# A change to a kernel

A Trainium2 kernel in Tile. Each change is traced through the code before it is run; then its result is given, and at the end why.

## The inputs

From the reference program:

~~~python
D_MODEL = 1024
BATCH = 1
SEQ = 1024
DEPTH = 2
N_A_LAYERS = DEPTH // 2
N_B_LAYERS = DEPTH - N_A_LAYERS
M_EXPAND = 2
M_D_INNER = M_EXPAND * D_MODEL
M_HEADDIM = 64
M_HEADS = M_D_INNER // M_HEADDIM
M_GROUPS = 4
M_D_STATE = 128
M_D_CONV = 4
M_CHUNK = 128
M_CONV_DIM = M_D_INNER + 2 * M_GROUPS * M_D_STATE
M_IN_DIM = 2 * M_D_INNER + 2 * M_GROUPS * M_D_STATE + M_HEADS
SB_HEAD_DIM = 64
SB_HEADS = D_MODEL // SB_HEAD_DIM
SB_WIDTH = SB_HEADS * SB_HEAD_DIM
SB_BLOCK = 128
EPS = 1e-6
kernel_name = 'yoco_mamba2_stickbreaking_adaln'
_drawn_inputs = setup_inputs
def setup_inputs(seed: int = 0) -> dict:
    key = jax.random.key(seed)
    ks = jax.random.split(key, 24)
    f32 = jnp.float32
    def nrm(k, shape, fan_in, mult=1.0):
        return jax.random.normal(k, shape, f32) * (mult * fan_in ** -0.5)
    def gain(k, shape):
        return 1.0 + 0.05 * jax.random.normal(k, shape, f32)
    def small(k, shape):
        return 0.01 * jax.random.normal(k, shape, f32)
    x = jax.random.normal(ks[0], (BATCH, SEQ, D_MODEL), f32)
    c = jax.random.normal(ks[1], (BATCH, D_MODEL), f32)
    ada_w = nrm(ks[2], (DEPTH, D_MODEL, 3 * D_MODEL), D_MODEL, 0.5)
    ada_b = small(ks[3], (DEPTH, 3 * D_MODEL))
    norm_g = gain(ks[4], (DEPTH, D_MODEL))
    m_in_w = nrm(ks[5], (N_A_LAYERS, D_MODEL, M_IN_DIM), D_MODEL)
    m_conv_w = nrm(ks[6], (N_A_LAYERS, M_D_CONV, M_CONV_DIM), M_D_CONV)
    m_conv_b = small(ks[7], (N_A_LAYERS, M_CONV_DIM))
    dt0 = jnp.exp(jax.random.uniform(ks[8], (N_A_LAYERS, M_HEADS), f32,
                                     np.log(1e-3).astype(np.float32), np.log(1e-1).astype(np.float32)))
    m_dt_bias = dt0 + jnp.log(-jnp.expm1(-dt0))
    m_a_log = jnp.log(jax.random.uniform(ks[9], (N_A_LAYERS, M_HEADS), f32, 1.0, 16.0))
    m_d = 1.0 + 0.1 * jax.random.normal(ks[10], (N_A_LAYERS, M_HEADS), f32)
    m_norm_g = gain(ks[11], (N_A_LAYERS, M_D_INNER))
    m_out_w = nrm(ks[12], (N_A_LAYERS, M_D_INNER, D_MODEL), M_D_INNER)
    kv_ada_w = nrm(ks[13], (D_MODEL, 2 * D_MODEL), D_MODEL, 0.5)
    kv_ada_b = small(ks[14], (2 * D_MODEL,))
    kv_norm_g = gain(ks[15], (D_MODEL,))
    kv_w = nrm(ks[16], (D_MODEL, 2 * SB_WIDTH), D_MODEL)
    sb_in_w = nrm(ks[17], (N_B_LAYERS, D_MODEL, 2 * SB_WIDTH), D_MODEL)
    sb_out_w = nrm(ks[18], (N_B_LAYERS, SB_WIDTH, D_MODEL), SB_WIDTH)
    final_g = gain(ks[19], (D_MODEL,))
    return {'x': x, 'c': c, 'ada_w': ada_w, 'ada_b': ada_b, 'norm_g': norm_g,
            'm_in_w': m_in_w, 'm_conv_w': m_conv_w, 'm_conv_b': m_conv_b,
            'm_dt_bias': m_dt_bias, 'm_a_log': m_a_log, 'm_d': m_d,
            'm_norm_g': m_norm_g, 'm_out_w': m_out_w,
            'kv_ada_w': kv_ada_w, 'kv_ada_b': kv_ada_b, 'kv_norm_g': kv_norm_g, 'kv_w': kv_w,
            'sb_in_w': sb_in_w, 'sb_out_w': sb_out_w, 'final_g': final_g}
def setup_inputs(seed=0):
    import zlib
    import numpy as np
    out = dict(_drawn_inputs(seed))
    spreads = {}
    factors = {'ada_b': 4.536,
     'm_conv_b': 8.0,
     'm_d': 2.99,
     'm_norm_g': 3.998,
     'kv_ada_b': 8.0,
     'kv_norm_g': 7.829}
    for name, (base, spread) in spreads.items():
        noise = np.random.default_rng([zlib.crc32(name.encode()), seed]).standard_normal(out[name].shape)
        drawn = base * np.exp(spread * noise) if base else spread * noise
        out[name] = __import__('jax').numpy.asarray(drawn.astype(out[name].dtype))
    for name, factor in factors.items():
        out[name] = (out[name] * factor).astype(out[name].dtype)
    return out
~~~

## The kernel

This version passes the check below. Parts that the changes do not touch are left out, as marked.

~~~python
from contextlib import ExitStack
import numpy as np
import concourse.bacc as _bacc
import concourse.bass as bass
import concourse.tile as _tile
from concourse import mybir
from concourse._compat import with_exitstack
from concourse.bass_utils import run_bass_kernel_spmd as _run
from concourse.masks import make_identity
F32 = mybir.dt.float32
F32R = mybir.dt.float32r
AF = mybir.ActivationFunctionType
ALU = mybir.AluOpType
PSUM = bass.MemoryType.PSUM
DRAM = bass.MemoryType.DRAM
P = 128
D = 1024
T = 1024
ND = D // P
NH = 2
HT = T // NH
DI = 2048
G = 4
HPG = 8
NC_ = T // P
CPH = HT // P
EPS = 1e-6
LAG = 3
AVD = 1
NPRE = 5
ADAP = 4
VEC = {}
_o = 0
for _n, _w in (("b_sh0", 8), ("b_sc0", 8), ("b_ga0", 8), ("b_kvsh", 8), ("b_kvsc", 8),
               ("b_sh1", 8), ("b_sc1", 8), ("b_ga1", 8), ("g0", 8), ("g1", 8), ("gkv", 8),
               ("gfin", 8), ("gm", 16), ("cw", 96), ("cb", 24), ("dsk", 16), ("dtb", 32),
               ("alog", 32)):
    VEC[_n] = (_o, _w)
    _o += _w
NV = _o
def f(ap):
    return ap.bitcast(F32)
@with_exitstack
def tile_trunk(ctx, tc, xT, c, vec, ada0, adar, wxbc, wwave, wdt, wz, wmo, wk, wv, wq, wqz, wso, out):
    nc = tc.nc
    V, S, Q, E, Y = nc.vector, nc.scalar, nc.gpsimd, nc.tensor, nc.sync
    def pool(es, name, bufs=1, **kw):
        return es.enter_context(tc.tile_pool(name=name, bufs=bufs, reuse_waits="tile", **kw))
    const = pool(ctx, "const")
    ident = const.tile([P, P], F32, name="ident")
    make_identity(nc, ident)
    ones = const.tile([P, P], F32, name="ones")
    Q.memset(ones, 1.0)
    epsb = const.tile([P, 1], F32, name="epsb")
    Q.memset(epsb, EPS)
    vt = const.tile([P, NV], F32, name="vt")
    def vv(n, i=None, m=1):
        o, w = VEC[n]
        if i is None:
            return vt[:, o:o + w]
        return vt[:, o + i:o + i + m]
    c_d = tc.dram_tile([8, P], F32, name="c_d")
    xs_d = [tc.dram_tile([6, P, T], F32, name=f"xs_d{g}") for g in range(G)]
    ac_d = tc.dram_tile([NC_ * 32, P], F32, name="ac_d")
    ea_d = tc.dram_tile([NC_ * 32, P], F32, name="ea_d")
    ys_d = [[tc.dram_tile([4, P, HT], F32, name=f"ys_d{g}_{hf}") for hf in range(NH)] for g in range(G)]
    x1_d = [[tc.dram_tile([P, HT], F32, name=f"x1_d{d}_{hf}") for hf in range(NH)] for d in range(ND)]
    kh_d = [tc.dram_tile([P, T], F32, name=f"kh_d{p}") for p in range(8)]
    kl_d = [tc.dram_tile([P, T], F32, name=f"kl_d{p}") for p in range(8)]
    vs_d = [tc.dram_tile([4, P, 8, 256], F32, name=f"vs_d{c}") for c in range(2)]
    gs_d = [[tc.dram_tile([P, HT], F32, name=f"gs_d{p}_{hf}") for hf in range(NH)] for p in range(8)]
    mod = const.tile([P, 8, 8], F32, name="mod")
    SH0, SC0, GA0, KSH, KSC, SH1, SC1, GA1 = range(8)
    act = pool(ctx, "act", bufs=32)
    pmm = pool(ctx, "pmm", bufs=2, space=PSUM)
    wp = {}
    def weight_pools(es, n, nr, nw):
        wp["r"] = pool(es, f"wraw{n}", bufs=nr)
        wp["h"] = pool(es, f"whp{n}", bufs=nw)
        wp["l"] = pool(es, f"wlp{n}", bufs=nw)
    esw = ctx.enter_context(ExitStack())
    weight_pools(esw, 0, 2, 2)
    esy = esw.enter_context(ExitStack())
    pdt = pool(esy, "pdtv")
    dtv, wdv, acv, eev, nac = [pdt.tile([P, NC_, 32], F32, name=n)
                               for n in ("dtv", "wdv", "acv", "eev", "nac")]
    def xi(m):
        return (m // 4, m % 4) if m < 16 else (m % 4, 4 + (m - 16) // 4)
    def act_tile(name):
        return act.tile([P, HT], F32R, tag="a", name=name)
    def mm_tile(name):
        return pmm.tile([P, HT], F32, tag="mm", name=name)
    def load_w(src, name, shape=(8, P), parts=1, pin=False):
        r = wp["r"].tile([P, *shape], F32, tag="r", name="r" + name)
        Y.dma_start(out=r, in_=src)
        h = wp["h"].tile([P, *shape], F32R, tag="h", name="h" + name)
        l = wp["l"].tile([P, *shape], F32R, tag="l", name="l" + name)
        n = shape[0] // parts
        for i in range(0, shape[0], n):
            cp = S.copy(h[:, i:i + n, :], r[:, i:i + n, :])
            if pin:
                tc.keep_in_program_order(cp)
            V.tensor_tensor(out=l[:, i:i + n, :], in0=r[:, i:i + n, :], in1=f(h[:, i:i + n, :]),
                            op=ALU.subtract)
        return h, l
    def mm3(ps, wh, wl, xh, xl, first, last):
        E.matmul(ps, wh, xh, start=first, stop=False)
        E.matmul(ps, wh, xl, start=False, stop=False)
        E.matmul(ps, wl, xh, start=False, stop=last)
    def mm3r(ps, xh, xl, wh, wl, first, last):
        E.matmul(ps, xh, wh, start=first, stop=False)
        E.matmul(ps, xh, wl, start=False, stop=False)
        E.matmul(ps, xl, wh, start=False, stop=last)
    def inv_rms(ps, r, t, n):
        S.activation(r, ps, AF.Ln, bias=epsb, scale=1.0 / n)
        S.activation(r, r, AF.Exp, scale=-0.5)
        refine(ps, r, t, n)
    def refine(ps, r, t, n):
        V.scalar_tensor_tensor(out=t, in0=r, scalar=-0.5 / n, in1=r, op0=ALU.mult, op1=ALU.mult)
        V.scalar_tensor_tensor(out=t, in0=ps, scalar=n * EPS, in1=t, op0=ALU.add, op1=ALU.mult)
        V.scalar_tensor_tensor(out=r, in0=t, scalar=1.5, in1=r, op0=ALU.add, op1=ALU.mult)
    def modulate(tp, x, rb, s, b, hi, lo, name):
        hx = tp.tile([P, HT], F32, tag="hx", name="hx" + name)
        V.scalar_tensor_tensor(out=hx, in0=x, scalar=s, in1=rb, op0=ALU.mult, op1=ALU.mult)
        S.activation(hi, hx, AF.Identity, bias=b)
        V.scalar_tensor_tensor(out=lo, in0=hx, scalar=b, in1=f(hi), op0=ALU.add, op1=ALU.subtract)
    h0 = [[None] * NH for _ in range(ND)]
    with ExitStack() as es:
        pp = pool(es, "pp1", bufs=3, space=PSUM)
        pcr = pool(es, "pcr")
        crow = pcr.tile([P, D], F32, name="crow")
        c8 = pcr.tile([8, P], F32, name="c8")
        Y.dma_start(out=c8, in_=c)
        S.activation(c8, c8, AF.Silu)
        tc.keep_in_program_order(S.preload_act_table_set("natural_log_exp_and_others"))
        tri = pcr.tile([P, P], F32, name="tri")
        Q.affine_select(out=tri, in_=ones, pattern=[[1, P]], compare_op=ALU.is_ge, fill=0.0, base=0,
                        channel_multiplier=-1)
        es0 = es.enter_context(ExitStack())
        px = pool(es0, "px")
        tp = pool(es0, "tp1", bufs=2)
        pada = pool(es0, "pada0", bufs=2)
        ET = mybir.EngineType
        ms = es0.enter_context(ExitStack())
        ms.enter_context(tc.manual_schedule(engines={ET.PE, ET.Activation, ET.Pool, ET.DVE}))
        xt = [[px.tile([P, HT], F32, name=f"x{d}_{hf}") for hf in range(NH)] for d in range(ND)]
        def load_x(hf, ds):
            for d in ds:
                Y.dma_start(out=xt[d][hf], in_=xT[d, :, hf * HT:(hf + 1) * HT])
        load_x(0, range(4))
        Y.dma_start(out=c_d, in_=c8)
        load_x(0, range(4, ND))
        Y.dma_start(out=crow, in_=c_d.rearrange("j p -> (j p)").partition_broadcast(P))
        NW = 3
        a0s, wws = [], []
        for d in range(ND):
            a0 = pada.tile([P, 2, D], F32, tag="a0", name=f"a0_{d}", bufs=4)
            Y.dma_start(out=a0, in_=ada0[d])
            ww = pada.tile([P, NW, P], F32, tag="ww", name=f"ww{d}", bufs=3)
            Y.dma_start(out=ww, in_=wwave[d])
            a0s.append(a0)
            wws.append(ww)
            if d == 0:
                Y.dma_start(out=vt, in_=vec)
                load_x(1, range(ND))
        rbs = [px.tile([P, HT], F32, name=f"rbx{hf}") for hf in range(NH)]
        whl = {}
        sps = [mm_tile(f"ssx{hf}") for hf in range(NH)]
        sqp = {}
        def squares(hf, *ds):
            for d in ds:
                sq = [tp.tile([P, HT], F32, tag="sq", name=f"sq{d}_{hf}_{i}", bufs=6) for i in range(2)]
                for i in range(2):
                    S.activation(sq[i], xt[d + i][hf], AF.Square)
                sqp[d, hf] = sq
        def square_add(hf, *ds):
            for d in ds:
                V.tensor_tensor(out=sqp[d, hf][0], in0=sqp[d, hf][0], in1=sqp[d, hf][1], op=ALU.add)
        def square_sum(hf, *ds):
            for d in ds:
                E.matmul(sps[hf], ones, sqp[d, hf][0], start=d == 0, stop=d == ND - 2)
        def rms(hf):
            inv_rms(sps[hf], rbs[hf], tp.tile([P, HT], F32, tag="rt", name=f"rt{hf}"), D)
        def gemv(d):
            for i, m in enumerate((SH0, SC0)):
                a = a0s[d][:, i, :]
                V.scalar_tensor_tensor(out=a, in0=a, scalar=1.0, in1=crow, op0=ALU.mult, op1=ALU.mult,
                                       accum_out=mod[:, m, d:d + 1])
        def split_w(d, eng):
            wh = pada.tile([P, NW, P], F32R, tag="wwh", name=f"wwh{d}", bufs=4)
            wl = pada.tile([P, NW, P], F32R, tag="wwl", name=f"wwl{d}", bufs=4)
            S.copy(wh, wws[d])
            eng.tensor_tensor(out=wl, in0=wws[d], in1=f(wh), op=ALU.subtract)
            whl[d] = wh, wl
        def load_dt():
            raw = wp["r"].tile([P, 8, 32], F32, tag="r", name="rdt")
            Y.dma_start(out=raw, in_=wdt)
            wd = wp["h"].tile([P, 8, 64], F32R, tag="h", name="hdt")
            S.copy(wd[:, :, 0:32], raw)
            V.tensor_tensor(out=wd[:, :, 32:64], in0=raw, in1=f(wd[:, :, 0:32]), op=ALU.subtract)
            return wd
        def bias(d):
            S.activation(mod[:, SC0, d:d + 1], mod[:, SC0, d:d + 1], AF.Identity, scale=vv("g0", d),
                         bias=vv("b_sc0", d))
            S.activation(mod[:, SH0, d:d + 1], mod[:, SH0, d:d + 1], AF.Identity, bias=vv("b_sh0", d))
        def scaled(d, hf):
            Q.tensor_tensor(out=xt[d][hf], in0=xt[d][hf], in1=rbs[hf], op=ALU.mult)
        hxs = {}
        def high(d, hf):
            hx = tp.tile([P, HT], F32, tag="hx", name=f"hx0_{d}_{hf}", bufs=3)
            S.activation(hx, xt[d][hf], AF.Identity, bias=mod[:, SH0, d:d + 1],
                         scale=mod[:, SC0, d:d + 1])
            h0[d][hf] = (act_tile(f"h0h{d}_{hf}"), act_tile(f"h0l{d}_{hf}"))
            S.copy(h0[d][hf][0], hx)
            hxs[d, hf] = hx
        def low(d, hf):
            hi, lo = h0[d][hf]
            V.tensor_tensor(out=lo, in0=hxs.pop((d, hf)), in1=f(hi), op=ALU.subtract)
        def wave_mm(d, hf):
            for m in range(NW):
                mm3(wave[m][:, hf * HT:(hf + 1) * HT], whl[d][0][:, m, :], whl[d][1][:, m, :],
                    *h0[d][hf], d == 0, d == ND - 1)
        wave = [pp.tile([P, T], F32, tag="pr", name=f"prw{m}") for m in range(NW)]
# ... lines 224 to 230 left out
        V.scalar_tensor_tensor(out=vv("b_sc0"), in0=vv("b_sc0"), scalar=1.0, in1=vv("g0"), op0=ALU.add,
                               op1=ALU.mult)
# ... lines 233 to 284 left out
        def conv(m, ps):
            ac = pc.tile([P, T], F32, tag="cv", name=f"cv{m}")
            S.activation(ac, ps, AF.Identity, bias=vv("cb", m), scale=vv("cw", m * 4 + 3))
            for i in range(1, 4):
                V.scalar_tensor_tensor(out=ac[:, i:], in0=ps[:, :T - i], scalar=vv("cw", m * 4 + 3 - i),
                                       in1=ac[:, i:], op0=ALU.mult, op1=ALU.add)
            sv = pc.tile([P, T], F32, tag="sv", name=f"sv{m}")
            S.activation(sv, ac, AF.Silu)
            Y.dma_start(out=xs_d[xi(m)[0]][xi(m)[1]], in_=sv)
        def ada_rest(i):
            dst = mod[:, (GA0, KSH, KSC, SH1, SC1, GA1)[i], :]
            for d in range(ND):
                r = pada.tile([P, D], F32, tag="ar", name=f"ar{i}_{d}", bufs=3)
                Y.dma_start(out=r, in_=adar[i, d])
                if d % ADAP == ADAP - 1:
                    Q.tensor_tensor(out=r, in0=r, in1=crow, op=ALU.mult)
                    S.activation(r, r, AF.Identity, accum_out=dst[:, d:d + 1])
                else:
                    V.scalar_tensor_tensor(out=r, in0=r, scalar=1.0, in1=crow, op0=ALU.mult,
                                           op1=ALU.mult, accum_out=dst[:, d:d + 1])
            bn, gn = ((GA0, "b_ga0", None), (KSH, "b_kvsh", None), (KSC, "b_kvsc", "gkv"),
                      (SH1, "b_sh1", None), (SC1, "b_sc1", "g1"), (GA1, "b_ga1", None))[i][1:]
            if gn is None:
                V.tensor_tensor(out=dst, in0=dst, in1=vv(bn), op=ALU.add)
            else:
                V.scalar_tensor_tensor(out=dst, in0=dst, scalar=1.0, in1=vv(bn), op0=ALU.add,
                                       op1=ALU.add)
                V.tensor_tensor(out=dst, in0=dst, in1=vv(gn), op=ALU.mult)
        def do_dt():
            sb = px.tile([64, T], F32, tag="sq", name="dtsb")
# ... lines 315 to 325 left out
            def tl(n):
                return px.tile(sh, F32, tag="dt" + n, name="dt" + n)
# ... lines 328 to 339 left out
            V.tensor_tensor(out=z2, in0=e, in1=e, op=ALU.mult)
            V.tensor_scalar(out=q, in0=z2, scalar1=1.0 / 17, scalar2=None, op0=ALU.mult)
            for n in (15, 13, 11, 9, 7, 5, 3):
                V.scalar_tensor_tensor(out=q, in0=q, scalar=1.0 / n, in1=z2, op0=ALU.add, op1=ALU.mult)
            V.scalar_tensor_tensor(out=q, in0=q, scalar=1.0, in1=e, op0=ALU.add, op1=ALU.mult)
            V.tensor_scalar(out=u, in0=u, scalar1=0.0, scalar2=None, op0=ALU.max)
            V.scalar_tensor_tensor(out=dtv, in0=q, scalar=2.0, in1=u, op0=ALU.mult, op1=ALU.add)
            an = px.tile([P, 32], F32, name="an")
            S.activation(an, vv("alog"), AF.Exp)
            a = tl("a")
            V.scalar_tensor_tensor(out=a, in0=dtv, scalar=-1.0, in1=an.unsqueeze(1).to_broadcast(sh),
                                   op0=ALU.mult, op1=ALU.mult)
            pa = mm_tile("pacum")
            a2 = a.rearrange("p c h -> p (c h)")
            E.matmul(pa[:, 0:256], tri, a2, start=True, stop=True)
            E.matmul(pa[:, 256:512], ones, a2, start=True, stop=True)
            V.tensor_copy(acv.rearrange("p c h -> p (c h)"), pa[:, 0:256])
            V.tensor_tensor(out=a2, in0=pa[:, 256:512], in1=acv.rearrange("p c h -> p (c h)"),
                            op=ALU.subtract)
            S.activation(eev.rearrange("p c h -> p (c h)"), pa[:, 256:512], AF.Exp)
            S.activation(a, a, AF.Exp)
            V.tensor_tensor(out=wdv, in0=a, in1=dtv, op=ALU.mult)
            V.tensor_scalar(out=nac, in0=acv, scalar1=-1.0, scalar2=None, op0=ALU.mult)
            pt2 = mm_tile("ptac")
            act2 = px.tile([P, 2, P], F32, name="act2")
            eat2 = px.tile([P, 2, P], F32, name="eat2")
            for i in range(2):
                E.transpose(pt2[:, i * P:(i + 1) * P],
                            acv.rearrange("p c h -> p (c h)")[:, i * P:(i + 1) * P], ident)
            V.tensor_copy(act2.rearrange("p a b -> p (a b)"), pt2[:, 0:256])
            S.activation(eat2.rearrange("p a b -> p (a b)"), pt2[:, 0:256], AF.Exp)
# ... lines 371 to 377 left out
        for m in range(NW):
            raw = pc.tile([P, T], F32, tag="rw", name=f"rw{m}", bufs=2)
            S.copy(raw, wave[m])
            conv(m, raw)
        for n, m in enumerate(todo):
            wh, wl = wnext if n == 0 else load_w(wxbc[m], f"x{m}")
            ps = pp.tile([P, T], F32, tag="pr", name=f"pr{m}")
            for k in range(ND):
                for hf in range(NH):
                    mm3(ps[:, hf * HT:(hf + 1) * HT], wh[:, k, :], wl[:, k, :], *h0[k][hf],
                        k == 0, k == ND - 1)
            conv(m, ps)
            if n >= 3 and n % 3 == 0 and n // 3 <= 6:
                ada_rest(n // 3 - 1)
    pyr = pool(esy, "pyr", bufs=3)
    pxa = pool(esy, "pxa")
    with ExitStack() as es:
        ms = es.enter_context(ExitStack())
        ms.enter_context(tc.manual_schedule(engines={mybir.EngineType.PE}))
        py = pool(es, "p2y", bufs=2)
        pst = pool(es, "p2s")
        pq = pool(es, "p2q", bufs=2)
        pw = pool(es, "p2w", bufs=2)
        ppt = pool(es, "p2t", space=PSUM)
        def zproj(g, hf, j, dst):
            wh, wl = load_w(wz[4 * g + j], f"z{g}_{hf}_{j}")
            ps = mm_tile(f"pz{g}_{hf}_{j}")
            for k in range(ND):
                mm3(ps, wh[:, k, :], wl[:, k, :], *h0[k][hf], k == 0, k == ND - 1)
                if k == ND - 1:
                    S.copy(dst, ps)
                yield
        def load_g(g, hf):
            n = f"{g}_{hf}"
            hs = slice(hf * HT, (hf + 1) * HT)
            xg = pw.tile([P, 4, HT], F32, tag="xg", name="xg" + n)
            Y.dma_start(out=xg, in_=xs_d[g][0:4, :, hs].rearrange("j p t -> p j t"))
            bt = pq.tile([P, HT], F32, tag="bt", name="bt" + n, bufs=1)
            Y.dma_start(out=bt, in_=xs_d[g][4, :, hs])
            ct = pq.tile([P, HT], F32, tag="ct", name="ct" + n)
            Y.dma_start(out=ct, in_=xs_d[g][5, :, hs])
            sz = pw.tile([P, 4, HT], F32, tag="sz", name="sz" + n)
            y = py.tile([P, 4, HT], F32, tag="y", name="y" + n)
            return dict(g=g, hf=hf, xg=xg, bt=bt, ct=ct, sz=sz, y=y)
        st = [pst.tile([P, 512], F32, name=f"st{g}") for g in range(G)]
        def chunk_a(u, c):
# ... lines 424 to 430 left out
            lm = pq.tile(sh3, F32, tag="lm", name="lm" + n, bufs=3)
            Y.dma_start(out=lm, in_=ac_d[r0:r0 + 8, :].rearrange("h t -> (h t)").partition_broadcast(P)
                        .rearrange("p (h t) -> p h t", t=P))
            eb = pq.tile([P, 4, P], F32, tag="eb", name="eb" + n, bufs=1)
# ... lines 435 to 441 left out
            px = ppt.tile([P, 512], F32, tag="px", name="px" + n)
            for j in range(4):
                E.transpose(px[:, j * P:(j + 1) * P], xg[:, j, cs], ident)
            pb = ppt.tile([P, 512], F32, tag="pb", name="pb" + n, bufs=2)
# ... lines 446 to 448 left out
            xd = pq.tile([P, HPG, 64], F32, tag="xd", name="xd" + n)
# ... lines 450 to 453 left out
        def chunk_c(u, c, px3, pb):
# ... lines 455 to 457 left out
            if c < NC_ - 1:
                xw = py.tile([P, HPG, 64], F32, tag="xw", name="xw" + n, bufs=1)
# ... lines 460 to 463 left out
                xh = py.tile([P, 512], F32R, tag="xwh", name="xwh" + n, bufs=1)
                xl = py.tile([P, 512], F32R, tag="xwl", name="xwl" + n, bufs=1)
# ... lines 466 to 469 left out
                bh, bl = [py.tile([P, P], F32R, tag=m, name=m + n, bufs=1) for m in ("bsh", "bsl")]
# ... lines 471 to 474 left out
        def chunk_b(u, c, sp, xd, px3, pb, lm, eb):
# ... lines 476 to 480 left out
            if c < NC_ - 1:
                ps = ppt.tile([P, 512], F32, tag="ps", name="ps" + n)
                mm3(ps, *sp["bs"], *sp["xw"], True, True)
            if c > 0:
                yo = ppt.tile([P, 4, P], F32, tag="yo", name="yo" + n)
# ... lines 486 to 497 left out
            yd = ppt.tile([P, 4, P], F32, tag="yd", name="yd" + n)
# ... lines 499 to 505 left out
        def gate(u, last):
            g, hf, xg, sz, y = u["g"], u["hf"], u["xg"], u["sz"], u["y"]
            n = f"{g}_{hf}"
            S.activation(sz, sz, AF.Silu)
            tc.keep_in_program_order(S.preload_act_table_set("natural_log_exp_and_others"))
            eng = V if last else Q
            sq = py.tile([P, HT], F32, tag="sq", name=f"sq{n}", bufs=1)
            for j in range(4):
                V.scalar_tensor_tensor(out=y[:, j, :], in0=xg[:, j, :], scalar=vv("dsk", 4 * g + j),
                                       in1=y[:, j, :], op0=ALU.mult, op1=ALU.add)
                eng.tensor_tensor(out=y[:, j, :], in0=y[:, j, :], in1=sz[:, j, :], op=ALU.mult)
                if j == 0:
                    S.activation(sq, y[:, 0, :], AF.Square)
                else:
                    sj = py.tile([P, HT], F32, tag="sq2", name=f"sq{n}_{j}")
                    S.activation(sj, y[:, j, :], AF.Square)
                    Q.tensor_tensor(out=sq, in0=sq, in1=sj, op=ALU.add)
            return sq
        def norm_store(u, sq):
            g, hf, y = u["g"], u["hf"], u["y"]
            n = f"{g}_{hf}"
            hs = slice(hf * HT, (hf + 1) * HT)
            ps = ppt.tile([P, HT], F32, tag="pb", name="rs" + n, bufs=2)
            E.matmul(ps, ones, sq, start=True, stop=True)
            r = py.tile([P, HT], F32, tag="rb", name="rb" + n, bufs=1)
            inv_rms(ps, r, py.tile([P, HT], F32, tag="sq2", name="rt" + n), 512)
            for j in range(4):
                V.scalar_tensor_tensor(out=y[:, j, :], in0=y[:, j, :], scalar=vv("gm", 4 * g + j), in1=r,
                                       op0=ALU.mult, op1=ALU.mult)
                Y.dma_start(out=ys_d[g][hf][j], in_=y[:, j, :])
        units = [load_g(0, 0)]
        for j in range(4):
# ... lines 538 to 541 left out
        todo = [(i, cc) for i in range(2 * G) for cc in range(CPH)]
        sq = None
        sp = chunk_c(units[0], 0, *stage[1:3])
        for n, (i, cc) in enumerate(todo):
            u = units[i]
            c = u["hf"] * CPH + cc
            if cc == 0 and i + 1 < 2 * G:
                units.append(load_g((i + 1) % G, (i + 1) // G))
            z = iter(())
# ... lines 551 to 553 left out
            for _ in range(3):
                next(z, None)
            cur = stage
            if n + 1 < len(todo):
# ... lines 558 to 560 left out
            for _ in range(3):
                next(z, None)
            if cc == 2 and i > 0:
                norm_store(units[i - 1], sq)
            chunk_b(u, c, sp, *cur)
            if n + 1 < len(todo):
                sp = chunk_c(*nxt, *stage[1:3])
            for _ in z:
                pass
            if cc == CPH - 1:
                sq = gate(u, n == len(todo) - 1)
        ms.close()
        norm_store(units[-1], sq)
    with ExitStack() as es:
        bact = pool(es, "bact", bufs=16)
        px1 = pool(es, "px1")
        tp = pool(es, "tp3", bufs=2)
        pp = pool(es, "pp3", space=PSUM)
        def b_tile(name):
            return bact.tile([P, HT], F32R, tag="b", name=name)
        def load_y(hf):
            hs = slice(hf * HT, (hf + 1) * HT)
            yy = []
            for k in range(16):
                mk = b_tile if hf == 1 and k < 8 else act_tile
                yy.append((mk(f"yh{k}_{hf}"), mk(f"yl{k}_{hf}")))
            for k in range(16):
                hi, lo = yy[k]
                r = pyr.tile([P, HT], F32, tag="yr", name=f"yr{k}_{hf}")
                Y.dma_start(out=r, in_=ys_d[k // 4][hf][k % 4])
                S.copy(hi, r)
                V.tensor_tensor(out=lo, in0=r, in1=f(hi), op=ALU.subtract)
            return yy
        x1 = [[None] * NH for _ in range(ND)]
        hk = [[None] * NH for _ in range(ND)]
        h1 = [[None] * NH for _ in range(ND)]
        rb = [None] * NH
        ynext = load_y(0)
        for hf in range(NH):
            hs = slice(hf * HT, (hf + 1) * HT)
            yy = ynext
            sqs = pxa.tile([P, HT], F32, tag="sqs", name=f"sqs1_{hf}")
            for d in range(ND):
                xr = (pxa if hf == 0 and d < 2 else px1).tile([P, HT], F32, name=f"x1_{d}_{hf}")
                x1[d][hf] = xr
                Y.dma_start(out=xr, in_=xT[d, :, hs])
                ps = mm_tile(f"po{d}_{hf}")
                for kh in range(2):
                    wh, wl = load_w(wmo[kh, d], f"o{d}_{hf}_{kh}")
                    for k in range(8):
                        mm3(ps, wh[:, k, :], wl[:, k, :], *yy[kh * 8 + k], kh + k == 0, kh * 8 + k == 15)
                V.scalar_tensor_tensor(out=x1[d][hf], in0=ps, scalar=mod[:, GA0, d:d + 1], in1=xr,
                                       op0=ALU.mult, op1=ALU.add)
                Y.dma_start(out=x1_d[d][hf], in_=x1[d][hf])
                if d == 0:
                    S.activation(sqs, x1[d][hf], AF.Square)
                else:
                    sq = tp.tile([P, HT], F32, tag="hx", name=f"sq1_{d}_{hf}")
                    S.activation(sq, x1[d][hf], AF.Square)
                    Q.tensor_tensor(out=sqs, in0=sqs, in1=sq, op=ALU.add)
            if hf == 0:
                ynext = load_y(1)
            ps = pp.tile([P, HT], F32, tag="ss", name=f"ss1_{hf}")
            E.matmul(ps, ones, sqs, start=True, stop=True)
            rb[hf] = px1.tile([P, HT], F32, name=f"rb1_{hf}")
            inv_rms(ps, rb[hf], tp.tile([P, HT], F32, tag="hx", name=f"rt1_{hf}"), D)
            mk = act_tile if hf == 0 else b_tile
            for d in range(ND):
                hk[d][hf] = (mk(f"hkh{d}_{hf}"), mk(f"hkl{d}_{hf}"))
                modulate(tp, x1[d][hf], rb[hf], mod[:, KSC, d:d + 1], mod[:, KSH, d:d + 1], *hk[d][hf],
                         f"k_{d}_{hf}")
        for hf in range(NH):
            hs = slice(hf * HT, (hf + 1) * HT)
            for m in range(8):
                wh, wl = load_w(wk[m], f"k{m}_{hf}")
                ps = mm_tile(f"pk{m}_{hf}")
                for k in range(ND):
                    mm3(ps, wh[:, k, :], wl[:, k, :], *hk[k][hf], k == 0, k == ND - 1)
                kh = tp.tile([P, HT], F32R, tag="kh", name=f"kh{m}_{hf}")
                kl = tp.tile([P, HT], F32R, tag="kl", name=f"kl{m}_{hf}")
                S.copy(kh, ps)
                V.tensor_tensor(out=kl, in0=ps, in1=f(kh), op=ALU.subtract)
                Y.dma_start(out=kh_d[m][:, hs], in_=f(kh))
                Y.dma_start(out=kl_d[m][:, hs], in_=f(kl))
            for ch in range(2):
                ps = [pp.tile([P, 512], F32, tag=f"v{s}", name=f"pv{s}_{ch}_{hf}") for s in range(4)]
                for kp in range(4):
                    wh, wl = load_w(wv[ch, kp], f"v{kp}_{ch}_{hf}", (2, 512))
                    for kk in range(2):
                        k = kp * 2 + kk
                        for s in range(4):
                            ss = slice(s * P, (s + 1) * P)
                            mm3r(ps[s], hk[k][hf][0][:, ss], hk[k][hf][1][:, ss], wh[:, kk, :],
                                 wl[:, kk, :], k == 0, k == ND - 1)
                for s in range(4):
                    vt_ = tp.tile([P, 4, 256], F32R, tag="vs", name=f"vs{s}_{ch}_{hf}")
                    pv = ps[s].rearrange("p (q a k) -> p q a k", a=2, k=64)
                    for a, oh in enumerate((0, 192)):
                        S.copy(vt_[:, :, oh:oh + 64], pv[:, :, a, :])
                    for a, (oh, ol) in enumerate(((0, 64), (192, 128))):
                        V.tensor_tensor(out=vt_[:, :, ol:ol + 64], in0=pv[:, :, a, :],
                                        in1=f(vt_[:, :, oh:oh + 64]), op=ALU.subtract)
                    Y.dma_start(out=vs_d[ch][:, :, hf * 4 + s, :].rearrange("q p k -> p q k"),
                                in_=f(vt_))
            if hf == 0:
                for h2 in range(NH):
                    for d in range(ND):
                        h1[d][h2] = (act_tile(f"h1h{d}_{h2}"), act_tile(f"h1l{d}_{h2}"))
                        modulate(tp, x1[d][h2], rb[h2], mod[:, SC1, d:d + 1], mod[:, SH1, d:d + 1],
                                 *h1[d][h2], f"1_{d}_{h2}")
    esw.close()
    weight_pools(ctx, 1, 2, 2)
    pg = pool(ctx, "pg", bufs=2)
    gg, x2p, part = [{}, {}], [], {}
    def split_g(hf, k, g):
        hi, lo = act_tile(f"gh{k}_{hf}"), act_tile(f"gl{k}_{hf}")
        S.copy(hi, g)
        V.tensor_tensor(out=lo, in0=g, in1=f(hi), op=ALU.subtract)
        gg[hf][k] = hi, lo
    def load_gs(hf, k):
        r = pg.tile([P, HT], F32, tag="gr", name=f"gr{k}_{hf}")
        Y.dma_start(out=r, in_=gs_d[k][hf])
        split_g(hf, k, r)
    with ExitStack() as es:
        pa = pool(es, "p5", bufs=2)
        pp = pool(es, "pp5", bufs=2, space=PSUM)
        def qproj(p):
            wh, wl = load_w(wq[p], f"q{p}", parts=4)
            qs[p] = [pa.tile([P, T], F32R, tag=f"q{a}", name=f"q{a}_{p}") for a in range(2)]
            for hf in (1, 0):
                hs = slice(hf * HT, (hf + 1) * HT)
                ps = mm_tile(f"pq{p}_{hf}")
                for k in range(ND):
                    mm3(ps, wh[:, k, :], wl[:, k, :], *h1[k][hf], k == 0, k == ND - 1)
                    if k == ND - 1:
                        for a in range(2):
                            S.copy(qs[p][a][0:64, hs], ps[64 * a:64 * a + 64])
                        for a in range(2):
                            V.tensor_tensor(out=qs[p][a][64:128, hs], in0=ps[64 * a:64 * a + 64],
                                            in1=f(qs[p][a][0:64, hs]), op=ALU.subtract)
                    yield
        def zproj1(p):
            wh, wl = load_w(wqz[p], f"qz{p}", parts=4)
            szs[p] = [None] * NH
            for hf in (1, 0):
                sz = pa.tile([P, HT], F32, tag="sz", name=f"qsz{p}_{hf}")
                szs[p][hf] = sz
                ps = mm_tile(f"pqz{p}_{hf}")
                for k in range(ND):
                    mm3(ps, wh[:, k, :], wl[:, k, :], *h1[k][hf], k == 0, k == ND - 1)
                    if k == ND - 1:
                        S.activation(sz, ps, AF.Sigmoid)
                        V.tensor_tensor(out=sz, in0=ps, in1=sz, op=ALU.mult)
                    yield
        def oproj(d):
            if d < NPRE:
                t = pg.tile([P, HT], F32, tag="x2", name=f"x2_{d}", bufs=NPRE)
                Y.dma_start(out=t, in_=x1_d[d][1])
                x2p.append(t)
            wh, wl = load_w(wso[d], f"so{d}", parts=4)
            ps = mm_tile(f"pso{d}")
            for k in range(7):
                mm3(ps, wh[:, k, :], wl[:, k, :], *gg[1][k], k == 0, k == 6 and d < NPRE)
                if k == 6 and d < NPRE:
                    V.scalar_tensor_tensor(out=t, in0=ps, scalar=mod[:, GA1, d:d + 1], in1=t,
                                           op0=ALU.mult, op1=ALU.add)
                yield
            part[d] = ps, wh, wl
        def load_head(p, a):
            kd = pa.tile([P, 2, T], F32R, tag="kd", name=f"kd{p}_{a}")
            ra = slice(64 * a, 64 * a + 64)
            for b in range(2):
                Y.dma_start(out=f(kd[0:64, b, :]), in_=(kl_d if b else kh_d)[p][ra])
                Y.dma_start(out=f(kd[64:128, b, :]), in_=(kh_d if b else kl_d)[p][ra])
            vv_ = pa.tile([P, 8, P], F32R, tag="vv", name=f"vv{p}_{a}")
            Y.dma_start(out=f(vv_), in_=vs_d[p // 4][p % 4, :, :, a * P:(a + 1) * P])
            return kd, vv_
        def scores(p, a, i):
# ... lines 739 to 744 left out
            kp = pa.tile([P, m + 1], F32, tag="kp" + bt, name="kp" + n)
            be = pa.tile([P, m], F32, tag="be" + bt, name="be" + n)
            cs = (slice(0, w // 2), slice(w // 2, w)) if big else (slice(0, w),)
            ps = [pp.tile([P, HT], F32, tag="sc", name=f"sc{n}_{c}", bufs=2)[:, 0:x.stop - x.start]
# ... lines 749 to 764 left out
        def transposes(p, a, i, be, ah, al):
            n = f"{p}_{a}_{i}"
            tc_ = slice((i % 2) * P, (i % 2 + 1) * P)
            for b0 in range(0, i + 1, 4):
                m = min(4, i + 1 - b0)
                ps = pp.tile([P, 4, P], F32, tag="at", name=f"at{n}_{b0}", bufs=3)
                for j in range(m):
                    E.transpose(ps[:, j, :], be[:, (b0 + j) * P:(b0 + j + 1) * P], ident)
                hi, lo = ah[b0 // 4][:, 0:m, tc_], al[b0 // 4][:, 0:m, tc_]
                S.copy(hi, ps[:, 0:m, :])
                V.tensor_tensor(out=lo, in0=ps[:, 0:m, :], in1=f(hi), op=ALU.subtract)
        def av(p, a, t, ah, al):
            n = f"{p}_{a}_{t}"
            vv_, g = heads[p, a][1], gs[p]
            ps = pp.tile([P, 256], F32, tag="av", name="av" + n, bufs=1)
            nj = 2 * t + 2
            for j in range(nj):
                cs = slice(P, 256) if j == nj - 1 else slice(0, 256)
                for x in (ah, al):
                    E.matmul(ps[:, cs], vv_[:, j, :], x[j // 4][:, j % 4, cs],
                             start=j == 0 and x is ah, stop=j == nj - 1 and x is al)
            mr = slice(64 * a, 64 * a + 64)
            orr = slice(64 - 64 * a, 128 - 64 * a)
            tmp = pa.tile([P, 256], F32, tag="ot", name="ot" + n)
            S.copy(tmp[mr], ps[orr])
            V.tensor_tensor(out=g[mr, t * 256:(t + 1) * 256], in0=ps[mr], in1=tmp[mr], op=ALU.add)
            if a == 1 and t in (1, 2):
                hf = t // 2
                hs = slice(hf * HT, (hf + 1) * HT)
                V.tensor_tensor(out=g[:, hs], in0=g[:, hs], in1=szs[p][hf], op=ALU.mult)
                if p < 7:
                    Y.dma_start(out=gs_d[p][hf], in_=g[:, hs])
                else:
                    split_g(hf, p, g[:, hs])
        es.enter_context(tc.manual_schedule(engines={mybir.EngineType.PE}))
        qs, szs, heads, gs = {}, {}, {}, {}
        for _ in qproj(0):
            pass
        heads[0, 0] = load_head(0, 0)
        def filler():
            for p in range(8):
                if p < 7:
                    yield from qproj(p + 1)
                yield from zproj1(p)
            for k in range(7):
                load_gs(1, k)
            for d in range(NPRE + 1):
                yield from oproj(d)
        fl = filler()
        for _ in range(8):
            next(fl)
        steps = [(p, a, i) for p in range(8) for a in range(2)
                 for i in (6, 7, 0, 1, 4, 5, 2, 3)]
        live, rows, ready = {}, {}, []
        for n in range(len(steps) + LAG + AVD):
            rate = (3, 2, 2, 2, 2, 2, 2, 1)[n % 8]
            m = n - LAG
            now, ready = [r for r in ready if r[0] <= n], [r for r in ready if r[0] > n]
            if 0 <= m < len(steps):
                p, a, i = steps[m]
                t = i // 2
                if i % 2 == 0:
                    rows[p, a, t] = [[pa.tile([P, 4, 256], F32R, tag=tg, name=f"{tg}{p}_{a}_{t}_{b}", bufs=3)
                                      for b in range((2 * t + 5) // 4)] for tg in ("ah", "al")]
                transposes(p, a, i, live.pop(m), *rows[p, a, t])
                if i % 2 == 1:
                    ready.append((n + AVD, (p, a, t, *rows.pop((p, a, t)))))
            for _ in range((rate + 1) // 2):
                next(fl, None)
            for r in now:
                av(*r[1])
            if n < len(steps):
                p, a, i = steps[n]
                if n % 8 == 0:
                    if a == 0:
                        gs[p] = pa.tile([P, T], F32, tag="g", name=f"g{p}", bufs=1)
                    m = n // 8 + 1
                    if m < 16:
                        heads[m // 2, m % 2] = load_head(m // 2, m % 2)
                live[n] = scores(p, a, i)
            for _ in range(rate // 2):
                next(fl, None)
        for _ in fl:
            pass
    with ExitStack() as es:
        pw = pool(es, "p6w")
        pf = pool(es, "p6", bufs=2)
        pp = pool(es, "pp6", bufs=2, space=PSUM)
        wos = {}
        def keep_w(d):
            r = wp["r"].tile([P, 8, P], F32, tag="r", name=f"rs{d}")
            Y.dma_start(out=r, in_=wso[d])
            h = pw.tile([P, 8, P], F32R, name=f"hs{d}")
            l = pw.tile([P, 8, P], F32R, name=f"ls{d}")
            S.copy(h, r)
            V.tensor_tensor(out=l, in0=r, in1=f(h), op=ALU.subtract)
            wos[d] = h, l
        def finish(hf, c0, c1, ds, x2, r):
            for d, t in zip(ds, x2):
                V.scalar_tensor_tensor(out=t, in0=t, scalar=vv("gfin", d), in1=r, op0=ALU.mult,
                                       op1=ALU.mult)
                Y.dma_start(out=out[d, :, hf * HT + c0:hf * HT + c1], in_=t)
                yield
        keep_w(NPRE + 1)
        keep_w(7)
        w7 = load_w(wso[:, :, 7, :].rearrange("d p c -> p d c"), "s7")
        done = iter(())
        for hf, c0, c1, ds in ((1, 0, 512, (0, 5, 1, 2, 3, 4, 6, 7)), (0, 0, 256, (6, 7, 0, 1, 2, 3, 4, 5)),
                               (0, 256, 512, (6, 7, 0, 1, 2, 3, 4, 5))):
            w = c1 - c0
            last = hf == 0 and c0 > 0
            n = f"{hf}_{c0}"
            sh = [P, w]
            sqs = pf.tile(sh, F32, tag="sqs", name="sqs2_" + n)
            pss = pp.tile([P, HT], F32, tag="ss", name="ss2_" + n)[:, 0:w]
            x2 = []
            if hf == 0:
                x2t = pf.tile([P, 8, w], F32, tag="x2q", name="x2_" + n)
            for i, d in enumerate(ds):
                if hf == 0:
                    t = x2t[:, i, :]
                elif d < NPRE:
                    t = x2p[d]
                else:
                    t = pf.tile(sh, F32, tag=f"x2_{d}", name=f"x2_{d}", bufs=1)
                if hf == 0 or d >= NPRE:
                    Y.dma_start(out=t, in_=x1_d[d][hf][:, c0:c1])
                if hf == 1 and d == NPRE:
                    ps = part[d][0]
                elif hf == 1:
                    ps = mm_tile(f"ps{d}_{n}")
                else:
                    ps = pp.tile([P, HT], F32, tag="pq", name=f"ps{d}_{n}", bufs=4)[:, 0:w]
                if hf == 1 and d < NPRE:
                    mm3(ps, w7[0][:, d, :], w7[1][:, d, :], *gg[1][7], True, True)
                elif hf == 1 and d == NPRE:
                    mm3(ps, part[d][1][:, 7, :], part[d][2][:, 7, :], *gg[1][7], False, True)
                else:
                    if d not in wos:
                        keep_w(d)
                    wh, wl = wos[d]
                    for k in range(ND):
                        h, l = gg[hf][k]
                        mm3(ps, wh[:, k, :], wl[:, k, :], h[:, c0:c1], l[:, c0:c1], k == 0, k == ND - 1)
                V.scalar_tensor_tensor(out=t, in0=ps, scalar=mod[:, GA1, d:d + 1], in1=t, op0=ALU.mult,
                                       op1=ALU.add)
                x2.append(t)
                if i == 0:
                    S.activation(sqs, t, AF.Square)
                else:
                    sq = pf.tile(sh, F32, tag="sq", name=f"sq2_{d}_{n}")
# ... lines 916 to 918 left out
                if last:
                    S.activation(t, t, AF.Identity, scale=vv("gfin", d))
                if hf == 1 and d == 4:
                    tc.keep_in_program_order(S.preload_act_table_set("natural_log_exp_and_others"))
                    for k in range(7):
                        load_gs(0, k)
                next(done, None)
            E.matmul(pss, ones, sqs, start=True, stop=False)
            E.matmul(pss, ones, sq, start=False, stop=True)
            r = pf.tile(sh, F32, tag="rb", name="rb2_" + n)
            inv_rms(pss, r, pf.tile(sh, F32, tag="sq", name="rt2_" + n), D)
# ... lines 930 to 936 left out
def _col_tiles(w):
    k, m = w.shape
    return np.ascontiguousarray(w.reshape(k // P, P, m // P, P).transpose(2, 1, 0, 3))
def layout(x, c, ada_w, ada_b, norm_g, m_in_w, m_conv_w, m_conv_b, m_dt_bias, m_a_log, m_d,
           m_norm_g, m_out_w, kv_ada_w, kv_ada_b, kv_norm_g, kv_w, sb_in_w, sb_out_w, final_g):
    con = np.ascontiguousarray
    def cols(v):
        return v.reshape(-1, P).T
    a = {}
    a["xT"] = con(x[0].T).reshape(ND, P, T)
# ... lines 947 to 950 left out
    vec = np.zeros((P, NV), np.float32)
# ... lines 952 to 972 left out
    a["wz"] = _col_tiles(w_in[:, :DI])
    a["wmo"] = con(_col_tiles(m_out_w[0]).reshape(8, P, 2, 8, P).transpose(2, 0, 1, 3, 4))
    a["wk"] = _col_tiles(kv_w[:, :D])
    a["wv"] = con(kv_w[:, D:].reshape(4, 2, P, 2, 512).transpose(3, 0, 2, 1, 4))
    a["wq"] = _col_tiles(sb_in_w[0][:, :D])
    a["wqz"] = _col_tiles(sb_in_w[0][:, D:])
    a["wso"] = _col_tiles(sb_out_w[0])
    return a
ORDER = ["xT", "c", "vec", "ada0", "adar", "wxbc", "wwave", "wdt", "wz", "wmo", "wk", "wv", "wq", "wqz",
         "wso"]
def kernel(**inputs):
    arrays = layout(**{k: np.asarray(v) for k, v in inputs.items()})
    nc = _bacc.Bacc("TRN2", target_bir_lowering=False, num_devices=1)
    args = [nc.dram_tensor(n, arrays[n].shape, mybir.dt.from_np(arrays[n].dtype),
                           kind="ExternalInput").ap() for n in ORDER]
    out = nc.dram_tensor("out", (ND, P, T), F32, kind="ExternalOutput").ap()
    with _tile.TileContext(nc, schedule_with_timeline_sim=True) as tc:
        tile_trunk(tc, *args, out)
    r = _run(nc, [arrays], core_ids=[0])
    o = np.asarray(r.results[0]["out"]).reshape(D, T)
    return np.ascontiguousarray(o.T)[None]
~~~

## The check

Each version is built for the chip and then run in the instruction-level simulator with its race detector on. The run must end, and the outputs must be finite and agree with the reference within bounds. A version can fail by a data race, a semaphore race, a deadlock, NaN or inf, wrong values, a read of memory that it has not written, or a refusal by the build. The simulator fills memory that was never written with NaN and refuses most reads of bytes that still belong to an earlier tile. Tile gives a tile its slot at its first write; tiles of one tag take their slots in the order in which the code first writes them, while other ready work may be reordered; a deadlock over slots is found when the kernel is built. The race detector takes semaphore waits and drains, with what follows from them, as order. Queue order serves between TensorE's matmuls and transposes, except in the row-tile case below; on another engine it does not order a compute instruction's write after an earlier compute instruction's read, whatever the distance. It also counts as data races, when nothing orders them, two engines on one PSUM bank and 32-partition quadrant, reads included; two matmuls from different row tiles of one tiling mode into one bank and quadrant; and two Pool instructions in which different Q7 cores both read or both write the same 16 partitions, the cores being counted from each operand's start partition. A wait on an engine's compute instruction covers its earlier compute instructions. Most reads of SBUF or PSUM bytes last written under another tensor's name are refused, padding included.

## Change 1, to the kernel above

~~~diff
--- before.py
+++ after.py
@@ -28,6 +28,7 @@
 LAG = 3
 AVD = 1
 NPRE = 5
+MOD1 = 1
 ADAP = 4
 VEC = {}
 _o = 0
@@ -41,7 +42,8 @@
 def f(ap):
     return ap.bitcast(F32)
 @with_exitstack
-def tile_trunk(ctx, tc, xT, c, vec, ada0, adar, wxbc, wwave, wdt, wz, wmo, wk, wv, wq, wqz, wso, out):
+def tile_trunk(ctx, tc, xT, c, vec, ada0, adar, wxbc, wwave, wdt, wz, wmo, wk, wv, wq, wqz, wso, out,
+               dbg=None):
     nc = tc.nc
     V, S, Q, E, Y = nc.vector, nc.scalar, nc.gpsimd, nc.tensor, nc.sync
     def pool(es, name, bufs=1, **kw):
@@ -119,9 +121,11 @@
         V.scalar_tensor_tensor(out=t, in0=r, scalar=-0.5 / n, in1=r, op0=ALU.mult, op1=ALU.mult)
         V.scalar_tensor_tensor(out=t, in0=ps, scalar=n * EPS, in1=t, op0=ALU.add, op1=ALU.mult)
         V.scalar_tensor_tensor(out=r, in0=t, scalar=1.5, in1=r, op0=ALU.add, op1=ALU.mult)
-    def modulate(tp, x, rb, s, b, hi, lo, name):
+    def modulate(tp, x, rb, s, b, hi, lo, name, pin=False):
         hx = tp.tile([P, HT], F32, tag="hx", name="hx" + name)
-        V.scalar_tensor_tensor(out=hx, in0=x, scalar=s, in1=rb, op0=ALU.mult, op1=ALU.mult)
+        i = V.scalar_tensor_tensor(out=hx, in0=x, scalar=s, in1=rb, op0=ALU.mult, op1=ALU.mult)
+        if pin:
+            tc.keep_in_program_order(i)
         S.activation(hi, hx, AF.Identity, bias=b)
         V.scalar_tensor_tensor(out=lo, in0=hx, scalar=b, in1=f(hi), op0=ALU.add, op1=ALU.subtract)
     h0 = [[None] * NH for _ in range(ND)]
@@ -389,6 +393,15 @@
             conv(m, ps)
             if n >= 3 and n % 3 == 0 and n // 3 <= 6:
                 ada_rest(n // 3 - 1)
+    if dbg and "xs" in dbg:
+        for m in range(24):
+            Y.dma_start(out=dbg["xs"][m], in_=xs_d[xi(m)[0]][xi(m)[1]])
+        Y.dma_start(out=dbg["dt"], in_=dtv)
+        Y.dma_start(out=dbg["ac"], in_=acv)
+        Y.dma_start(out=dbg["wd"], in_=wdv)
+        Y.dma_start(out=dbg["mod"], in_=mod)
+    if dbg and dbg.get("stop") == 1:
+        return
     pyr = pool(esy, "pyr", bufs=3)
     pxa = pool(esy, "pxa")
     with ExitStack() as es:
@@ -571,6 +584,12 @@
                 sq = gate(u, n == len(todo) - 1)
         ms.close()
         norm_store(units[-1], sq)
+    if dbg and "ys" in dbg:
+        for k in range(16):
+            for hf in range(2):
+                Y.dma_start(out=dbg["ys"][k, :, hf * HT:(hf + 1) * HT], in_=ys_d[k // 4][hf][k % 4])
+    if dbg and dbg.get("stop") == 2:
+        return
     with ExitStack() as es:
         bact = pool(es, "bact", bufs=16)
         px1 = pool(es, "px1")
@@ -629,6 +648,17 @@
                 hk[d][hf] = (mk(f"hkh{d}_{hf}"), mk(f"hkl{d}_{hf}"))
                 modulate(tp, x1[d][hf], rb[hf], mod[:, KSC, d:d + 1], mod[:, KSH, d:d + 1], *hk[d][hf],
                          f"k_{d}_{hf}")
+        if dbg and "x1" in dbg:
+            for k in range(8):
+                for hf in range(2):
+                    Y.dma_start(out=dbg["x1"][k, :, hf * HT:(hf + 1) * HT], in_=x1_d[k][hf])
+        if dbg and dbg.get("stop") == 3:
+            return
+        def mod1(hf):
+            for d in range(ND):
+                h1[d][hf] = (act_tile(f"h1h{d}_{hf}"), act_tile(f"h1l{d}_{hf}"))
+                modulate(tp, x1[d][hf], rb[hf], mod[:, SC1, d:d + 1], mod[:, SH1, d:d + 1],
+                         *h1[d][hf], f"1_{d}_{hf}", pin=True)
         for hf in range(NH):
             hs = slice(hf * HT, (hf + 1) * HT)
             for m in range(8):
@@ -642,6 +672,8 @@
                 V.tensor_tensor(out=kl, in0=ps, in1=f(kh), op=ALU.subtract)
                 Y.dma_start(out=kh_d[m][:, hs], in_=f(kh))
                 Y.dma_start(out=kl_d[m][:, hs], in_=f(kl))
+                if hf == 1 and m == MOD1:
+                    mod1(1)
             for ch in range(2):
                 ps = [pp.tile([P, 512], F32, tag=f"v{s}", name=f"pv{s}_{ch}_{hf}") for s in range(4)]
                 for kp in range(4):
@@ -663,11 +695,14 @@
                     Y.dma_start(out=vs_d[ch][:, :, hf * 4 + s, :].rearrange("q p k -> p q k"),
                                 in_=f(vt_))
             if hf == 0:
-                for h2 in range(NH):
-                    for d in range(ND):
-                        h1[d][h2] = (act_tile(f"h1h{d}_{h2}"), act_tile(f"h1l{d}_{h2}"))
-                        modulate(tp, x1[d][h2], rb[h2], mod[:, SC1, d:d + 1], mod[:, SH1, d:d + 1],
-                                 *h1[d][h2], f"1_{d}_{h2}")
+                mod1(0)
+        if dbg and "kd" in dbg:
+            for k in range(8):
+                Y.dma_start(out=dbg["kd"][k, 0], in_=kh_d[k])
+                Y.dma_start(out=dbg["kl"][k], in_=kl_d[k])
+                Y.dma_start(out=dbg["vs"][k], in_=vs_d[k // 4][k % 4])
+        if dbg and dbg.get("stop") == 4:
+            return
     esw.close()
     weight_pools(ctx, 1, 2, 2)
     pg = pool(ctx, "pg", bufs=2)
@@ -678,7 +713,7 @@
         V.tensor_tensor(out=lo, in0=g, in1=f(hi), op=ALU.subtract)
         gg[hf][k] = hi, lo
     def load_gs(hf, k):
-        r = pg.tile([P, HT], F32, tag="gr", name=f"gr{k}_{hf}")
+        r = pg.tile([P, HT], F32, tag="gr", name=f"gr{k}_{hf}", bufs=3)
         Y.dma_start(out=r, in_=gs_d[k][hf])
         split_g(hf, k, r)
     with ExitStack() as es:
@@ -818,6 +853,7 @@
         live, rows, ready = {}, {}, []
         for n in range(len(steps) + LAG + AVD):
             rate = (3, 2, 2, 2, 2, 2, 2, 1)[n % 8]
+            rate += 4 * (n in (2, 3))
             m = n - LAG
             now, ready = [r for r in ready if r[0] <= n], [r for r in ready if r[0] > n]
             if 0 <= m < len(steps):
@@ -846,6 +882,12 @@
                 next(fl, None)
         for _ in fl:
             pass
+        if dbg and "gs" in dbg:
+            for k in range(8):
+                for hf in range(2):
+                    Y.dma_start(out=dbg["gs"][k, :, hf * HT:(hf + 1) * HT], in_=gs_d[k][hf])
+        if dbg and dbg.get("stop") == 5:
+            return
     with ExitStack() as es:
         pw = pool(es, "p6w")
         pf = pool(es, "p6", bufs=2)
@@ -891,7 +933,7 @@
                     Y.dma_start(out=t, in_=x1_d[d][hf][:, c0:c1])
                 if hf == 1 and d == NPRE:
                     ps = part[d][0]
-                elif hf == 1:
+                elif hf == 1 and d < NPRE:
                     ps = mm_tile(f"ps{d}_{n}")
                 else:
                     ps = pp.tile([P, HT], F32, tag="pq", name=f"ps{d}_{n}", bufs=4)[:, 0:w]
~~~

### Trace

1. The hunks in order.
 - `MOD1 = 1`, and `dbg=None` as a last parameter.
 - `modulate` gains `pin`, which hands its first VectorE instruction to `tc.keep_in_program_order`.
 - Five `dbg` blocks of DMA stores and early returns.
 - `mod1(hf)` replaces the double loop over `h2`: half 0 stays after the V projection of half 0, and half 1 moves into the K loop of half 1 after m = 1. It touches tags "a" and "hx".
 - `load_gs` gets `bufs=3` on tag "gr" (2048 B more per partition).
 - `rate += 4 * (n in (2, 3))` moves the attention filler forward.
 - In the last phase d = 6 and 7 of half 1 take PSUM tag "pq" instead of "mm".

2. `dbg`: `kernel` calls `tile_trunk(tc, *args, out)`, so `dbg` is None. Each `if dbg and ...` is false, and nothing is emitted or returned early.

3. `mod1`, tag "a", 32 slots. The order of allocation is y half 0 (32 tiles), y half 1 with k = 8..15 (16), hk half 0 (16), h1 half 0 (16), h1 half 1 (16). Is that order changed? Half 0 still precedes half 1. h1 half 0 takes the slots of y half 1, last read by the output projection. h1 half 1 takes those of hk half 0, last read by the K and V matmuls of half 0. All those readers are emitted before `mod1(1)`, at `if hf == 1 and m == MOD1`. The slots can be freed.

4. The pin on VectorE: can program order there close a cycle? The pinned instruction needs an "hx" slot (2 buffers), freed by the `S.activation` and the second VectorE instruction of an earlier `modulate`, both emitted earlier. It reads `x1` and `rb`, written in the previous loop, and `mod`, written earlier; `px1` and `pxa` are still open. The parameter `hf` of `mod1` does not alter the outer loop's `hf`. No later instruction is needed by it.

5. Space for "gr" in the last phase, in bytes: const 512+512+32+1248+256 = 2560; act 65536; weights 24576; pg 3*2048+5*2048 = 16384; p6w 8*2*4096 = 65536; p6 4096 (sqs) + 16384 (x2q) + 6144 (x2_5..7) + 4096 (sq) + 4096 (rb) = 34816. The sum is 209408 against about 212,800 usable (the Trainium skill's SBUF page gives about 208 KiB), so the printed tiles fit with about 3,400 to spare. In the attention phase some lines of `scores` are left out, so that total cannot be formed.

6. PSUM of the last phase: `mm` 2 banks, `ss` 2, `pq` 4, eight in all, unchanged. For d = 6, 7 the slice `[:, 0:w]` has w = 512, one whole bank. `keep_w(NPRE + 1)` and `keep_w(7)` supply `wos[6]` and `wos[7]`. The tiles of `pq` are each read by VectorE and then freed. That closes.

7. The filler's rate. Each iteration runs `(rate + 1) // 2` calls before the `av` calls and `rate // 2` after `scores`, hence `rate` calls. Eight steps sum to 3+2*6+1 = 16; 8 calls run before the loop; the change adds 8 in steps 2 and 3. Running totals after the change: n=0: 11, n=1: 13, n=2: 19, n=3: 25, n=7: 32, n=11: 41, n=15: 48. From n = 3 on they are 8 above the old ones.

8. Does the earlier `qproj(2)` block PE? Its half-1 copies are in call 40, at n = 11 before `scores` 11, and write the slots of `qs[0]`, which are read until n = 15. The copy into q1 must wait for step 15. Its PSUM tile is then held, but half 0 starts at call 41 in the other "mm" slot, and call 48 comes at n = 15. The next "mm" tile is wanted by call 49 at n = 16, after the matmuls of `scores` 15 on PE. No cycle; the pattern repeats every 16 steps and 32 calls.

9. Tag "sz" (2 buffers): `zproj1(1)` writes its half-1 tile in call 56, at n = 19. The previous tile's reader is `av(0, 1, 2)`. Step 13 holds i = 5, its transposes come at n = 16, and its `av` at n = 17. The half-0 tile is written in call 64 at n = 23, after `av(0, 1, 1)` at n = 19. These close too.

10. The end of the filler: `for k in range(7): load_gs(1, k)`. It reads `gs_d[k][1]`, stored by `Y.dma_start(out=gs_d[p][hf], in_=g[:, hs])` within `av` with a = 1 and t = 2. Is every store emitted before the load? The projections yield 16 times each: p = 0..6 give 7*32 = 224 and p = 7 gives 16, total 240. So call 241 runs all seven `load_gs` and the first matmuls of `oproj(0)`.

11. When call 241 comes: steps 0..111 are 14 blocks of 16, which is 224; with 8 before and 8 added, 240 at the end of n = 111. At n = 112 the rate is 3, so two calls come before the `av` loop, and the first is call 241.

12. When `gs_d[6][1]` is stored: p = 6, a = 1 has steps 104..111, and i = 4, 5 are steps 108 and 109. `m = n - LAG` puts the transposes of 109 at n = 112; `ready.append((n + AVD, ...))` sets n = 113. At n = 112 `now` cannot contain it. The store is therefore emitted at n = 113, one iteration after its load.

13. Cross-check with the old rate: 232 calls at the end of n = 111, then 235, 237, 239, and 241 at n = 115, after the `av` at 113. The old code was in order; the added 8 calls cross the boundary.

14. Consequence: dependencies follow the accesses as traced. The load of `gs_d[6][1]` has no earlier writer; the store of it becomes a write after that read. `gs_d[6][1]` is its own DRAM tile with no other writer, so the load reads bytes never written. For k = 0..5 the last store is at n = 97 or earlier, which is in order.

15. Weighing: the moved `mod1`, the PSUM tag and the slot rotations hold. The read of `gs_d[6][1]` before its only store is fixed by trace order, whatever the schedule. The simulator's NaN fill would otherwise carry into `gg[1][6]`, but the read itself is met first. The forecast is a failure by a read of memory never written.

Verdict before the run: it reads memory that it has not written, or goes out of bounds (chance of passing: 4 in 100).

### Result

The version deadlocked.

~~~text
DeadlockException: Deadlock detected!
Tile qsz7_1_12890 (needed by I-13023, InstActivation from kernel.py::747) is waiting for a slot of tag 'sz' of pool 'p5' (bufs=2); all of that tag's slots are held by qsz6_0_12704, qsz6_1_12538.
Tile vv7_1_13294 (needed by I-13295, InstDMACopy from kernel.py::771) is waiting for a slot of tag 'vv' of pool 'p5' (bufs=2); all of that tag's slots are held by vv6_1_12552, vv7_0_12903.
Tile gr3_0_14193 (needed by I-14194, InstDMACopy from kernel.py::717) is waiting for a slot of tag 'gr' of pool 'pg' (bufs=3); all of that tag's slots are held by gr0_0_14175, gr1_0_14181, gr2_0_14187.
Tile pso0_13281 (needed by I-13282, InstMatmult from kernel.py::109) is waiting for a slot of tag 'mm' of pool 'pmm' (bufs=2); all of that tag's slots are held by pqz7_0_13052, pqz7_1_12891.
Tile hso2_13580 (needed by I-13582, InstTensorCopy from kernel.py::102) is waiting for a slot of tag 'h' of pool 'whp1' (bufs=2); all of that tag's slots are held by hso0_13271, hso1_13418.
Tile rso4_13905 (needed by I-13906, InstDMACopy from kernel.py::97) is waiting for a slot of tag 'r' of pool 'wraw1' (bufs=2); all of that tag's slots are held by rso2_13578, rso3_13733.
If the tiles on a line above must be live at the same time, raise bufs= for their tag or give some of them another tag.
  line 1031, in kernel: with _tile.TileContext(nc, schedule_with_timeline_sim=True) as tc:
~~~

## Trying a fix

`qsz7_1` needs the `sz` slot of `qsz6_1`, whose reader is in `av(6, 1, 2)`, at n = 113. `p = 7` has no `qproj`, so its half-1 projection ends at call 232, n = 107, and `pqz7_1` keeps its `mm` bank. `pqz7_0` holds the other. With `rate += 4 * (n in (2, 3))`, call 241 comes at n = 112: the matmul of `pso0` waits for `mm` and, PE being in program order, blocks the `av` at n = 113 that would free `sz`. The `vv`, `h`, `r` and `gr` lines appear to follow from this. Steps 11 and 12 set the same boundary for `gs_d[6][1]`, loaded before its store. The repair must keep call 241's work behind n = 113; a pause before `load_gs(1, k)` cures both orders and keeps the early calls.

~~~diff
--- before.py
+++ after.py
@@ -842,4 +842,6 @@
                     yield from qproj(p + 1)
                 yield from zproj1(p)
+            for _ in range(8):
+                yield
             for k in range(7):
                 load_gs(1, k)
~~~

Calls 241 to 248 become empty, so the loads and `pso0` come with call 249, after `scores` at n = 115. That is where the unchanged kernel had them, behind the store and the `sz` reader at n = 113. The last projection needs no third `mm` bank before then. The filler's remaining calls are drained after the loop. The left-out lines of `scores`, the third `gr` buffer and the pinned `mod1` remain the risks; none shows a cycle in the printed code. Chance of passing: 88 in 100.

The patched version passed the check.

The run confirms that eight empty calls before `load_gs(1, k)` let the build finish and the check pass; nothing was run on a chip. The patch cures both orders, since pso0 and the load of `gs_d[6][1]` now follow the `av` calls of n = 113. It gives up the eight-call lead for the `load_gs(1, k)` loads and `oproj`, while the projections keep theirs. The pause and the added rate are both constants, tied together by hand.

## Why change 1 failed

An engine held in program order must not meet an instruction that waits for a slot whose release depends on a later instruction of that same engine. The rule comes from `manual_schedule(engines={mybir.EngineType.PE})` and the fixed `bufs`. Before the change call 241 fell at n = 115, after `scores`, so the releasing `av` calls came first. The second rule: a DRAM tile's store must be emitted before its load, and the same call count ensured that.

On a chip. The build stops while the instructions are being ordered, so no program exists and nothing reaches a chip.

The trace in hindsight. Step 8's "the pattern repeats every 16 steps and 32 calls" is false at the last trip. Step 9's counts hold for `zproj1(1)`, but it stopped there, and they do not carry over to `zproj1(7)`. The `if p < 7:` in `filler` breaks that pattern: `zproj1(7)` comes 16 calls early. Steps 10 to 12 held the needed numbers but applied them only to `gs_d`.

Steps 11 to 13 count correctly, and what they find is a second fault. The message agrees with it: gr0_0 already holds a slot, and "gr" tiles are first written in code order, so gr6_1 was placed earlier. What the simulator would have said of that load was never seen. The patched version lacks the fault: there the load is in call 249, at n = 115. Step 15's "the read itself is met first" is false, because slot deadlocks are found when the kernel is built. Its "the slot rotations hold" is false too, since the rotation of "sz" is what fails.

To carry over. When a change advances filler work on an engine held in program order, recheck each rotating tag at the filler's irregular last trip: where the reader that frees the slot depends on work on that engine, that work must be emitted before the next instruction on that engine that needs a buffer held up by the wait.
